# A change to a kernel

A Trainium2 kernel in Tile. Each change is traced through the code before it is run; then its result is given, and at the end why.

## The inputs

From the reference program:

~~~python
D_MODEL = 1024
BATCH = 1
SEQ = 512
DEPTH = 1
N_HEADS = 4
HEAD_DIM = D_MODEL // 8
MIX_W = N_HEADS * HEAD_DIM
N_BRANCH = 3
CHUNK = 64
GLA_RANK = 16
GLA_TAU = 16
CONV_K = 4
D_FF = 4 * D_MODEL
EPS = 1e-6
kernel_name = 'hybrid_mlstm_gla_gdn_block'
_first_inputs = setup_inputs
_narrow_inputs = setup_inputs
~~~

The reference program's inputs, by name, type and shape:

~~~text
x: float32 [1, 512, 1024]
w_in: float32 [1, 1024, 9248]
b_if: float32 [1, 8]
w_gla_lr: float32 [1, 16, 512]
b_gla: float32 [1, 512]
conv_gdn: float32 [1, 4, 1536]
a_log: float32 [1, 4]
dt_bias: float32 [1, 4]
g_norm_mix: float32 [1, 1024]
g_norm_mlp: float32 [1, 1024]
g_head_mlstm: float32 [1, 512]
g_head_gla: float32 [1, 512]
g_head_gdn: float32 [1, 512]
w_up: float32 [1, 3, 512, 1024]
w_out: float32 [1, 1024, 1024]
w_mlp_in: float32 [1, 1024, 4096]
w_mlp_out: float32 [1, 4096, 1024]
g_final: float32 [1024]
~~~

## The kernel

This version passes the check below.

~~~python
from contextlib import ExitStack
import concourse.bass as bass
import concourse.tile as tile
from concourse import mybir
from concourse._compat import with_exitstack
F32 = mybir.dt.float32
F32R = mybir.dt.float32r
I32 = mybir.dt.int32
U8 = mybir.dt.uint8
AF = mybir.ActivationFunctionType
ALU = mybir.AluOpType
P = 128
D = 1024
S = 512
H = 4
NC = 4
MW = 512
DFF = 4096
EPS = 1e-6
NEG = -1.0e30
NSLOT = 47
SLOTN = 516
NTMP = 5
NWARM = 10
C_ID, C_M0, C_M1, C_SGN, C_LV, C_N = 0, 128, 256, 384, 385, 449
P_GMIX, P_GMLP, P_GM, P_GL, P_GD, P_BGLA, P_CONV, P_BIAS, P_ALOG, P_N = 0, 8, 16, 20, 24, 28, 32, 80, 81, 82
T_DK, T_DV, T_DQ, T_MQ, T_MK, T_LQ, T_LK, T_GATE = 0, 2, 4, 6, 8, 10, 12, 14
G_DZ, G_MV, G_MO, G_LV, G_LR = 0, 1, 2, 3, 4
class Stream:
    def __init__(self):
        self.t = 0.0
        self.done = {}
        self.sides = []
    def cost(self, us):
        self.t += us
    def mark(self, key, lat=2.0):
        self.done[key] = self.t + lat
    def add(self, gen):
        self.sides.append([gen, 0.0, None])
    def poll(self):
        again = True
        while again:
            again = False
            for sd in list(self.sides):
                gen, ready, need = sd
                if need is not None:
                    if not all(k in self.done for k in need):
                        continue
                    ready = sd[1] = max(ready, max(self.done[k] for k in need))
                    sd[2] = None
                if ready > self.t:
                    continue
                try:
                    y = next(gen)
                except StopIteration:
                    self.sides.remove(sd)
                    continue
                if isinstance(y, tuple):
                    sd[2] = y
                else:
                    sd[1] = self.t + y
                again = True
                break
    def drain(self, key):
        while key not in self.done:
            self.t += 0.5
            self.poll()
            assert self.sides or key in self.done, key
        self.t = max(self.t, self.done[key])
@with_exitstack
def hybrid_block(ctx, tc, xT, w_cm, w_tm, w_sc, w_up, w_out, w_mi, w_mo, w_lr, prm, cst, g_fin, out, dbg=None):
    nc = tc.nc
    cp = ctx.enter_context(tc.tile_pool(name="cp", bufs=1))
    wp = ctx.enter_context(tc.tile_pool(name="wp", bufs=3))
    sp = ctx.enter_context(tc.tile_pool(name="sp", bufs=NSLOT))
    ep = ctx.enter_context(tc.tile_pool(name="ep", bufs=1))
    tp = ctx.enter_context(tc.tile_pool(name="tp", bufs=2))
    gp = ctx.enter_context(tc.tile_pool(name="gp", bufs=4, space=bass.MemoryType.PSUM))
    mp = ctx.enter_context(tc.tile_pool(name="mp", bufs=4, space=bass.MemoryType.PSUM))
    st = Stream()
    ctx.enter_context(tc.manual_schedule(engines={mybir.EngineType.PE}))
    def slot(name, dt=F32, n=S):
        return sp.tile([P, SLOTN], dt, name=name, tag="s")[:, :n]
    def tmp(name, dt=F32):
        return ep.tile([P, S], dt, name=name, tag="e", bufs=NTMP)
    def gps(name):
        return gp.tile([P, 512], F32, name=name, tag="g")
    def mps(name):
        return mp.tile([P, 512], F32, name=name, tag="m")
    def small(name, n, dt=F32, bufs=4):
        return tp.tile([P, n], dt, name=name, tag=f"t{n}", bufs=bufs)
    def h4(t):
        return t.rearrange("p (a b) -> p a b", a=4)
    def bc(col, n=P):
        return col.unsqueeze(2).broadcast_to([col.shape[0], col.shape[1], n])
    def blk(i, w=P):
        return slice(i * w, (i + 1) * w)
    def mm(o, a, b, start=True, stop=True):
        nc.tensor.matmul(o, a, b, start=start, stop=stop)
        st.cost(max(0.056, o.shape[-1] / 600.0))
    def tr(o, a, idn=None):
        nc.tensor.transpose(o, a, ident if idn is None else idn)
        st.cost(max(0.056, o.shape[-1] / 1200.0))
    def mm3(ps, ah, al, bh, bl, first, last):
        nc.tensor.matmul(ps, al, bh, start=first, stop=False)
        nc.tensor.matmul(ps, ah, bl, start=False, stop=False)
        nc.tensor.matmul(ps, ah, bh, start=False, stop=last)
        st.cost(3 * max(0.109, ps.shape[-1] / 2360.0))
    def rsqrt(o, v, n):
        i = small("rs_i", n, I32)
        t = small("rs_t", n)
        y = i.bitcast(F32)
        nc.vector.tensor_single_scalar(i, v.bitcast(I32), 1, op=ALU.logical_shift_right)
        nc.vector.tensor_scalar(i, i, -1.0, float(0x5F3759DF), op0=ALU.mult, op1=ALU.add)
        for k in range(3):
            nc.vector.tensor_mul(t, y, y)
            nc.vector.scalar_tensor_tensor(t, t, -0.5, v, op0=ALU.mult, op1=ALU.mult)
            nc.vector.scalar_tensor_tensor(o if k == 2 else y, t, 1.5, y, op0=ALU.add, op1=ALU.mult)
    def behind(*engines):
        es = ExitStack()
        for g in engines:
            last = next((i for i in reversed(nc.cur_bb.bb.instructions) if i.engine == g.engine), None)
            if last is not None:
                es.enter_context(tc.issue_after(last))
        return es
    cs = cp.tile([P, C_N], F32, name="cs")
    pr = cp.tile([P, P_N], F32, name="pr")
    nc.gpsimd.dma_start(pr, prm)
    nc.gpsimd.dma_start(cs[:, :C_LV], cst[:, :C_LV])
    ident = cs[:, C_ID:C_ID + P]
    ones = cp.tile([P, 1], F32, name="ones")
    nc.vector.memset(ones, 1.0)
    xh = cp.tile([P, 8, S], F32R, name="uh", tag="uh")
    xl = cp.tile([P, 8, S], F32R, name="ul", tag="ul")
    xk, vh, vl = [], [], []
    onem = slot("onem", n=P)
    nc.vector.memset(onem, 1.0)
    def token_sums(pss, sums):
        for t in range(4):
            mm(pss[:, t:t + 1], sums[:, blk(t)], ones)
    pss = mps("pss")
    rc = cp.tile([P, 4], F32, name="rc")
    for i in range(NWARM):
        mm(pss[:, P:2 * P], onem, onem)
    def gen_u():
        acc = slot("xacc")
        for k in range(8):
            yield (f"x{k}",)
            sq = tmp(f"xsq{k}") if k else acc
            nc.scalar.activation(sq, xk[k], AF.Square)
            if k:
                nc.gpsimd.tensor_add(acc, acc, sq)
        yield 4.45
        token_sums(pss, acc)
        v = small("v4", 4)
        nc.vector.tensor_scalar(v, pss[:, :4], 1.0 / D, EPS, op0=ALU.mult, op1=ALU.add)
        rsqrt(rc, v, 4)
        for t in range(4):
            nc.gpsimd.tensor_mul(mv[t][:, :, :P], mv[t][:, :, :P], bc(rc[:, t:t + 1].broadcast_to([P, 4])))
        dg = tmp("dg")
        for t in range(4):
            nc.vector.tensor_scalar_mul(dg[:, blk(t)], ident, rc[:, t:t + 1])
        yield 4.79
        prb = mps("prb")
        for t in range(4):
            mm(prb[:, blk(t)], onem, dg[:, blk(t)])
        rb = slot("rb")
        nc.scalar.copy(rb, prb)
        for k in range(8):
            uf = tmp(f"uf{k}")
            nc.vector.scalar_tensor_tensor(uf, xk[k], pr[:, P_GMIX + k:P_GMIX + k + 1], rb, op0=ALU.mult, op1=ALU.mult)
            nc.scalar.copy(xh[:, k], uf)
            nc.vector.tensor_sub(xl[:, k], uf, xh[:, k].bitcast(F32))
        st.mark("u")
    def load_w(src, name):
        a, b = src.shape[1], src.shape[2]
        r = wp.tile([P, a, b], F32, name=name + "r", tag="raw")
        nc.sync.dma_start(r, src)
        h_ = wp.tile([P, a, b], F32R, name=name + "h", tag="wh")
        l_ = wp.tile([P, a, b], F32R, name=name + "l", tag="wl")
        nc.scalar.copy(h_, r)
        nc.vector.tensor_sub(l_, r, h_.bitcast(F32))
        return h_, l_
    def load_w1(src, name):
        r = slot(name + "r")
        nc.sync.dma_start(r, src)
        h_, l_ = slot(name + "h", F32R), slot(name + "l", F32R)
        nc.scalar.copy(h_, r)
        nc.vector.tensor_sub(l_, r, h_.bitcast(F32))
        return h_, l_
    def proj_cm(idx, name, evac):
        for j in range(2):
            wh, wl = load_w(w_cm[2 * idx + j], f"{name}{j}")
            ps = gps(f"{name}p{j}")
            for k in range(8):
                mm3(ps, wh[:, k], wl[:, k], xh[:, k], xl[:, k], k == 0, k == 7)
                st.poll()
            evac(j, ps)
        st.mark(name)
    def proj_tm(g, name, evac, fromv=False):
        pss = [gps(f"{name}p{t}") for t in range(4)]
        for half in range(2):
            for q in range(2):
                wh, wl = load_w(w_tm[g, 2 * half + q], f"{name}{half}{q}")
                for t in range(4):
                    for kk in range(2):
                        k = half * 4 + q * 2 + kk
                        ah, al = (vh[k], vl[k]) if fromv else (xh[:, k], xl[:, k])
                        mm3(pss[t], ah[:, blk(t)], al[:, blk(t)], wh[:, kk], wl[:, kk], k == 0, k == 7)
                    if half and q:
                        evac(t, pss[t])
                    st.poll()
        st.mark(name)
    def silu2_to(dst, ps, name):
        sg = tmp(name)
        nc.scalar.activation(sg, ps, AF.Tanh, scale=0.5)
        nc.vector.scalar_tensor_tensor(dst, sg, 1.0, ps, op0=ALU.add, op1=ALU.mult)
    def softplus_(yt, nm):
        e = tmp(nm + "e")
        nc.scalar.activation(e, yt, AF.Abs)
        nc.scalar.activation(e, e, AF.Exp, scale=-1.0)
        ln = tmp(nm + "ln")
        nc.scalar.activation(ln, e, AF.Ln, bias=1.0)
        w = tmp(nm + "w")
        nc.vector.tensor_scalar(w, e, 1.0, -1.0, op0=ALU.add, op1=ALU.add)
        nc.gpsimd.tensor_sub(e, e, w)
        nc.gpsimd.tensor_add(ln, ln, e)
        nc.vector.scalar_tensor_tensor(yt, yt, 0.0, ln, op0=ALU.max, op1=ALU.add)
    def branch_out(tok, gcol, nm, res):
        for h in range(4):
            ps = mps(f"{nm}o{h}")
            for c in range(4):
                tr(ps[:, blk(c)], tok[c][:, blk(h)])
            g = pr[:, gcol + h:gcol + h + 1]
            hh = slot(f"{nm}hh{h}", F32R)
            hl = slot(f"{nm}hl{h}", F32R)
            nc.scalar.mul(hh, ps, g)
            nc.vector.scalar_tensor_tensor(hl, ps, g, hh.bitcast(F32), op0=ALU.mult, op1=ALU.subtract)
            res.append((hh, hl))
            yield 0.0
        st.mark(nm, 12.29)
    mv, smo = [None] * 4, [None] * 4
    def mv_evac(t, ps):
        v = slot(f"mv{t}", n=516).rearrange("p (h d) -> p h d", h=4)
        nc.gpsimd.memset(v[:, :, P:P + 1], 1.0)
        nc.scalar.copy(v[:, :, :P], h4(ps))
        mv[t] = v
    def smo_evac(t, ps):
        smo[t] = slot(f"smo{t}")
        nc.scalar.activation(smo[t], ps, AF.Sigmoid, scale=rc[:, t:t + 1])
    st.add(gen_u())
    pmv = [gps(f"mvp{t}") for t in range(4)]
    for k in range(8):
        x_ = slot(f"xk{k}")
        nc.sync.dma_start(x_, xT[k])
        g = pr[:, P_GMIX + k:P_GMIX + k + 1]
        h_, l_ = slot(f"vh{k}", F32R), slot(f"vl{k}", F32R)
        nc.scalar.mul(h_, x_, g)
        nc.vector.scalar_tensor_tensor(l_, x_, g, h_.bitcast(F32), op0=ALU.mult, op1=ALU.subtract)
        xk.append(x_)
        vh.append(h_)
        vl.append(l_)
        wh, wl = load_w1(w_tm[G_MV, k // 2, :, k % 2], f"mv{k}")
        for t in range(4):
            mm3(pmv[t], h_[:, blk(t)], l_[:, blk(t)], wh, wl, k == 0, k == 7)
        st.mark(f"x{k}", 1.25)
        st.poll()
    for t in range(4):
        mv_evac(t, pmv[t])
    st.mark("mv")
    with behind(nc.sync):
        proj_tm(G_MO, "mo", smo_evac, fromv=True)
    st.drain("u")
    wsh, wsl = load_w(w_sc, "sc")
    psc = gps("psc")
    for k in range(8):
        mm3(psc, wsh[:, k], wsl[:, k], xh[:, k], xl[:, k], k == 0, k == 7)
        st.poll()
    nc.scalar.dma_start(cs[:, C_LV:], cst[:, C_LV:])
    st.mark("sc")
    rows = slot("rows", F32R)
    col = cp.tile([P, 4, 4, 4], F32, name="col")
    b_c, B_c, a_c, lb_c = (col[:, :, g].rearrange("p c h -> p h c") for g in range(4))
    cw = cp.tile([P, 7, 16], F32, name="cw")
    def hc(i):
        return cw[:, i].rearrange("p (h c) -> p h c", h=4)
    NB, BETA, NBE, ENM, EKT, RK, RQ = range(7)
    bl = cp.tile([P, 16], F32, name="bl")
    ebl = cp.tile([P, 16], F32, name="ebl")
    eb = cp.tile([P, 16], F32, name="eb")
    scr = nc.dram_tensor("scr_rows", (12, S), F32, kind="Internal").ap()
    em = [[None, None] for _ in range(4)]
    def gen_scalars():
        yield ("sc",)
        nc.scalar.copy(rows[:96], psc[:96])
        nc.vector.tensor_sub(rows[32:64], psc[32:64], rows[32:64].bitcast(F32))
        y = tmp("scy")
        nc.vector.tensor_scalar(y, psc, pr[:, P_BIAS:P_BIAS + 1], cs[:, C_SGN:C_SGN + 1], op0=ALU.add, op1=ALU.mult)
        li = tmp("li")
        nc.vector.tensor_copy(li[64:68], y[64:68])
        softplus_(y, "sc")
        scl = small("scl", 1)
        nc.scalar.activation(scl, pr[:, P_ALOG:P_ALOG + 1], AF.Exp)
        nc.vector.tensor_scalar(y, y, scl, -1.0, op0=ALU.mult, op1=ALU.mult)
        csum = tmp("csum")
        nc.gpsimd.memset(csum, 0.0)
        one = ones.broadcast_to([P, S])
        nc.vector.tensor_tensor_scan(csum[32:36], one[32:36], y[32:36], 0.0, op0=ALU.mult, op1=ALU.add)
        for c in range(4):
            nc.vector.tensor_tensor_scan(csum[0:4, blk(c)], one[0:4, :P], y[0:4, blk(c)], 0.0, op0=ALU.mult, op1=ALU.add)
        nc.vector.tensor_sub(csum[64:68], li[64:68], csum[32:36])
        nc.vector.tensor_copy(csum[96:100], y[96:100])
        crow = tmp("crow")[0:4]
        nc.vector.tensor_add(crow, csum[0:4], csum[96:100])
        mrow = tmp("mrow")
        nc.vector.tensor_tensor_scan(mrow[64:68], csum[64:68], csum[64:68], 0.0, op0=ALU.max, op1=ALU.max)
        nmrow = tmp("nmrow")
        nc.vector.tensor_scalar_mul(nmrow[64:68], mrow[64:68], -1.0)
        nc.sync.dma_start(scr[0:4], csum[0:4])
        nc.sync.dma_start(scr[4:8], crow)
        nc.sync.dma_start(scr[8:12], nmrow[64:68])
        yield 19.2
        pcol = mps("pcol")
        for c in range(4):
            tr(pcol[:, blk(c)], csum[:, blk(c)])
        nc.vector.tensor_copy(col, pcol.rearrange("p (c g r) -> p c g r", c=4, g=4)[:, :, :, 0:4])
        pcm = mps("pcm")
        for c in range(4):
            tr(pcm[:, blk(c, 4)], mrow[64:68, blk(c)], cs[64:68, C_ID + 64:C_ID + 68])
        nc.vector.tensor_scalar_mul(hc(NB), b_c, -1.0)
        nc.scalar.activation(hc(BETA), lb_c, AF.Exp)
        nc.scalar.activation(eb.rearrange("p (h c) -> p h c", h=4), b_c, AF.Exp)
        t16 = small("t16", 16)
        t44 = t16.rearrange("p (h c) -> p h c", h=4)
        nc.vector.tensor_add(t44, lb_c, b_c)
        nc.scalar.activation(hc(NBE), t44, AF.Exp)
        nc.vector.tensor_scalar_mul(cw[:, NBE], cw[:, NBE], -1.0)
        t16 = small("t16", 16)
        t44 = t16.rearrange("p (h c) -> p h c", h=4)
        nc.vector.tensor_add(t44, B_c, pcm[:, :16].rearrange("p (c h) -> p h c", c=4))
        nc.scalar.activation(hc(ENM), t44, AF.Exp, scale=-1.0)
        msk = cs[:, C_M0:C_M0 + 256].rearrange("p (o a b) -> p o a b", o=1, a=2).broadcast_to([P, 2, 2, P])
        for h in range(4):
            for u in range(2):
                e = slot(f"em{h}{u}").rearrange("p (c a b) -> p c a b", c=2, a=2)
                for i in range(2):
                    nc.sync.dma_start(e[:, :, i, :], scr[4 * i + h, blk(u, 256)].rearrange("(c t) -> c t", c=2).partition_broadcast(P))
                nc.vector.tensor_copy(bl[:, 4 * h + 2 * u:4 * h + 2 * u + 2], e[:, :, 0, P - 1])
                nc.gpsimd.tensor_add(e, e, msk)
                em[h][u] = e
        nc.scalar.activation(ebl, bl, AF.Exp)
        t16 = small("t16", 16)
        nc.vector.tensor_add(t16, bl, cw[:, NB])
        nc.scalar.activation(cw[:, EKT], t16, AF.Exp)
        st.mark("cols", 8.28)
    st.add(gen_scalars())
    kc, vc, qc = [None] * 4, [None] * 4, [None] * 4
    def conv_evac(which, dst, h0):
        def f(j, ps):
            h = h0 + j
            w = lambda i: pr[:, P_CONV + (which * 4 + h) * 4 + i:P_CONV + (which * 4 + h) * 4 + i + 1]
            a = slot(f"cv{which}{h}")
            nc.scalar.mul(a, ps, w(3))
            for d in (1, 2, 3):
                nc.vector.scalar_tensor_tensor(a[:, d:], ps[:, :S - d], w(3 - d), a[:, d:], op0=ALU.mult, op1=ALU.add)
            sg = tmp("cvs")
            nc.scalar.activation(sg, a, AF.Sigmoid)
            nc.gpsimd.tensor_mul(a, a, sg)
            dst[h] = a
            st.mark(f"cv{which}{h}", 17.0)
        return f
    knh, knT, bvh = [None] * 4, [None] * 4, [None] * 4
    def gen_k(h):
        yield (f"cv1{h}", "cols")
        pk = mps(f"pk{h}")
        for c in range(4):
            tr(pk[:, blk(c)], kc[h][:, blk(c)])
        ssk = small("ssk", 4)
        for c in range(4):
            sq = small("sqk", P)
            nc.scalar.activation(sq, pk[:, blk(c)], AF.Square, accum_out=ssk[:, c:c + 1])
        v4 = small("v4", 4)
        nc.vector.tensor_scalar_add(v4, ssk, EPS)
        rsqrt(cw[:, RK, blk(h, 4)], v4, 4)
        k_ = slot(f"kn{h}")
        nc.vector.tensor_mul(h4(k_), h4(pk), bc(cw[:, RK, blk(h, 4)]))
        knh[h] = k_
        yield 10.0
        pk = mps(f"pkt{h}")
        for c in range(4):
            tr(pk[:, blk(c)], k_[:, blk(c)])
        t = slot(f"knT{h}")
        nc.scalar.copy(t, pk)
        knT[h] = t
        st.mark(f"kn{h}", 3.6)
        nc.gpsimd.tensor_mul(h4(k_), h4(k_), bc(cw[:, EKT, blk(h, 4)]))
    def gen_v(h):
        yield (f"cv2{h}", "cols")
        pv = mps(f"pv{h}")
        for c in range(4):
            tr(pv[:, blk(c)], vc[h][:, blk(c)])
        t = slot(f"bv{h}")
        nc.vector.tensor_mul(h4(t), h4(pv), bc(cw[:, BETA, blk(h, 4)]))
        bvh[h] = t
    ub = slot("ub")
    ub4 = ub.rearrange("p (c h t) -> p c h t", c=4, h=4)
    def gen_q(h):
        yield (f"cv0{h}", f"kn{h}")
        for u in range(2):
            for c in range(2):
                nc.scalar.activation(em[h][u][:, c], em[h][u][:, c], AF.Exp, bias=cw[:, NB, h * 4 + 2 * u + c:h * 4 + 2 * u + c + 1])
        for u in range(2):
            pg = mps(f"pg{h}{u}")
            for cc in range(2):
                c = u * 2 + cc
                kk = knT[h][:, blk(c)]
                mm(pg[:, cc * 256:cc * 256 + P], kk, qc[h][:, blk(c)])
                mm(pg[:, cc * 256 + P:cc * 256 + 256], kk, kk)
            ev = em[h][u].rearrange("p c a b -> p (c a b)")
            nc.vector.tensor_mul(ev, ev, pg)
            for i in range(4):
                sl = blk(i, 32)
                (nc.vector if u else nc.gpsimd).tensor_scalar_mul(ub4[sl, 2 * u:2 * u + 2, h, :], em[h][u][sl, :, 1, sl], -1.0)
        st.mark(f"pg{h}", 0.49)
    def gen_rq():
        yield tuple(f"pg{h}" for h in range(4))
        yield 52.75
        ssq = tp.tile([P, 16], F32, name="ssq", bufs=1)
        for h in range(4):
            pq = mps(f"pqt{h}")
            for c in range(4):
                tr(pq[:, blk(c)], qc[h][:, blk(c)])
            for c in range(4):
                nc.scalar.activation(small("sqk", P), pq[:, blk(c)], AF.Square, accum_out=ssq[:, 4 * h + c:4 * h + c + 1])
            yield 13.12
        nc.vector.tensor_scalar(ssq, ssq, float(P), float(P) * EPS, op0=ALU.mult, op1=ALU.add)
        rsqrt(cw[:, RQ], ssq, 16)
        st.mark("rq")
    dz = [None] * 4
    hdT = []
    def gen_gdn():
        yield tuple(f"pg{h}" for h in range(4)) + ("cv22", "cv23")
        scu = nc.dram_tensor("scr_u", (4, 32, 16, 32), F32, kind="Internal").ap()
        scx = nc.dram_tensor("scr_x", (4, 16, 32, 32), F32, kind="Internal").ap()
        Z = tp.tile([64, 32, 32], F32, name="Z", bufs=1)
        nc.sync.dma_start(scu.rearrange("i s c t -> (i s) (c t)"), ub)
        for i in range(4):
            nc.sync.dma_start(Z[blk(i, 16)], scu[i].rearrange("s c t -> c s t"))
        Zf = Z.rearrange("p a b -> p (a b)")
        tm = tp.tile([64, 256], F32, name="tmU", bufs=1)
        with behind(nc.gpsimd):
            for s in range(30, 0, -1):
                n = 31 - s
                t_ = tm[:, :s * n].rearrange("p (a b) -> p a b", a=s)
                nc.gpsimd.tensor_mul(t_, Z[:, 0:s, s:s + 1].broadcast_to([64, s, n]), Z[:, s:s + 1, s + 1:].broadcast_to([64, s, n]))
                nc.gpsimd.tensor_add(Z[:, 0:s, s + 1:], Z[:, 0:s, s + 1:], t_)
            nc.gpsimd.memset(Zf[:, ::33], 1.0)
        nc.sync.dma_start(scx.rearrange("i c s t -> (i c) (s t)"), Zf)
        xb = slot("xb")
        for i in range(4):
            nc.sync.dma_start(xb[blk(i, 32)].rearrange("p (c t) -> p c t", c=16), scx[i].rearrange("c s t -> s c t"))
        xb4 = xb.rearrange("p (c h t) -> p c h t", c=4, h=4)
        yield 50.0
        xn = slot("xn")
        xn4 = xn.rearrange("p (c h t) -> p c h t", c=4, h=4)
        with behind(nc.vector, nc.gpsimd):
            nc.vector.transpose(xn, xb)
            for h in range(4):
                for i in range(4):
                    for u in range(2):
                        (nc.vector if u else nc.gpsimd).tensor_copy(em[h][u][blk(i, 32), :, 1, blk(i, 32)], xb4[blk(i, 32), 2 * u:2 * u + 2, h, :])
        yield 13.8
        pY = mps("pY")
        for c in range(4):
            for h in range(4):
                o = blk(c * 4 + h, 32)
                for i in (0, 2):
                    mm(pY[blk(i + 1, 32), o], em[h][c // 2][blk(i, 32), c % 2, 1, blk(i + 1, 32)], xn4[blk(i, 32), c, h, :])
        Yt = slot("Yt")
        for i in (1, 3):
            nc.vector.tensor_scalar_mul(Yt[blk(i, 32)], pY[blk(i, 32)], -1.0)
        yield 6.88
        pZ = mps("pZ")
        pT = mps("pT")
        for c in range(4):
            for h in range(4):
                o = blk(c * 4 + h, 32)
                e = em[h][c // 2][:, c % 2, 1]
                for i in (0, 2):
                    mm(pZ[blk(i, 32), o], Yt[blk(i + 1, 32), o], e[blk(i + 1, 32), blk(i + 1, 32)])
                mm(pT[32:64, o], e[32:64, 32:64], Yt[32:64, o])
        Tn = [slot(f"Tn{u}").rearrange("p (a t) -> p a t", a=8) for u in range(2)]
        for u in range(2):
            us = blk(u, 256)
            nc.gpsimd.memset(Tn[u][0:32, :, 32:64], 0.0)
            nc.vector.tensor_copy(Tn[u][0:32, :, 0:32], xn[0:32, us].rearrange("p (a t) -> p a t", a=8))
            nc.vector.tensor_copy(Tn[u][32:64, :, 32:64], xn[32:64, us].rearrange("p (a t) -> p a t", a=8))
            nc.vector.tensor_copy(Tn[u][32:64, :, 0:32], pT[32:64, us].rearrange("p (a t) -> p a t", a=8))
        for i in (0, 2):
            z4 = pZ[blk(i, 32)].rearrange("p (c h t) -> p c h t", c=4, h=4)
            for h in range(4):
                for u in range(2):
                    nc.scalar.copy(em[h][u][blk(i, 32), :, 1, blk(i + 1, 32)], z4[:, 2 * u:2 * u + 2, h])
        yield 1.79
        for half in range(2):
            pY = mps("pY2")
            for c in range(2):
                for h in range(4):
                    mm(pY[64:128, blk(c * 4 + h, 64)], em[h][half][0:64, c, 1, 64:128], Tn[half][0:64, c * 4 + h, :])
            nc.vector.tensor_scalar_mul(Tn[half][64:128], pY[64:128].rearrange("p (a t) -> p a t", a=8), -1.0)
        yield 4.35
        for half in range(2):
            pZ = mps("pZ2")
            for c in range(2):
                for h in range(4):
                    mm(pZ[0:64, blk(c * 4 + h, 64)], Tn[half][64:128, c * 4 + h, :], em[h][half][64:128, c, 1, 64:128])
            z4 = pZ[0:64].rearrange("p (c h t) -> p c h t", c=2, h=4)
            for h in range(4):
                nc.scalar.copy(em[h][half][0:64, :, 1, 64:128], z4[:, :, h])
        yield 19.76
        yield ("dz", "rq")
        Sst = None
        hd = []
        for c in range(4):
            if c:
                pk = mps(f"pks{c}")
                for h in range(4):
                    mm(pk[:, blk(h)], knT[h][:, blk(c)], Sst[:, blk(h)])
                r_ = slot(f"r{c}")
                for h in range(4):
                    nc.vector.scalar_tensor_tensor(r_[:, blk(h)], pk[:, blk(h)], cw[:, NBE, h * 4 + c:h * 4 + c + 1], bvh[h][:, blk(c)],
                                                   op0=ALU.mult, op1=ALU.add)
                pq = mps(f"pqs{c}")
                for h in range(4):
                    mm(pq[:, blk(h)], qc[h][:, blk(c)], Sst[:, blk(h)])
                oq = tmp(f"oq{c}")
                for h in range(4):
                    nc.scalar.mul(oq[:, blk(h)], pq[:, blk(h)], eb[:, h * 4 + c:h * 4 + c + 1])
                yield 4.93
            pn = mps(f"pvn{c}")
            for h in range(4):
                mm(pn[:, blk(h)], em[h][c // 2][:, c % 2, 1], r_[:, blk(h)] if c else bvh[h][:, blk(0)])
            vn = slot(f"vn{c}")
            nc.scalar.copy(vn, pn)
            yield 2.45
            if c < 3:
                pu = mps(f"pu{c}")
                for h in range(4):
                    mm(pu[:, blk(h)], knh[h][:, blk(c)], vn[:, blk(h)])
                Sn = slot(f"S{c}")
                if c:
                    for h in range(4):
                        nc.vector.scalar_tensor_tensor(Sn[:, blk(h)], Sst[:, blk(h)], ebl[:, h * 4 + c:h * 4 + c + 1], pu[:, blk(h)],
                                                       op0=ALU.mult, op1=ALU.add)
                else:
                    nc.scalar.copy(Sn, pu)
                Sst = Sn
            po = mps(f"po{c}")
            for h in range(4):
                mm(po[:, blk(h)], em[h][c // 2][:, c % 2, 0], vn[:, blk(h)])
            o_ = tmp(f"o{c}")
            if c:
                nc.vector.tensor_add(o_, oq, po)
            else:
                nc.scalar.copy(o_, po)
            ss = small("sso", 4)
            for h in range(4):
                sq = small("sqk", P)
                nc.scalar.activation(sq, o_[:, blk(h)], AF.Square, scale=cw[:, RQ, h * 4 + c:h * 4 + c + 1], accum_out=ss[:, h:h + 1])
            v4 = small("v4", 4)
            nc.vector.tensor_scalar(v4, ss, 4.0 / P, 4.0 * EPS, op0=ALU.mult, op1=ALU.add)
            f4 = small("f4", 4)
            rsqrt(f4, v4, 4)
            nc.vector.tensor_mul(f4, f4, hc(RQ)[:, :, c])
            for h in range(4):
                nc.vector.scalar_tensor_tensor(dz[c][:, blk(h)], o_[:, blk(h)], f4[:, h:h + 1], dz[c][:, blk(h)], op0=ALU.mult, op1=ALU.mult)
            hd.append(dz[c])
            if dbg is not None:
                nc.sync.dma_start(dbg["hd"][blk(c)], hd[c])
            yield 7.39
        yield 12.94
        yield from branch_out(hd, P_GD, "hd", hdT)
    for h in range(4):
        st.add(gen_k(h))
        st.add(gen_v(h))
        st.add(gen_q(h))
    st.add(gen_rq())
    st.add(gen_gdn())
    for i in range(2):
        proj_cm(T_DK + i, f"dk{i}", conv_evac(1, kc, 2 * i))
        proj_cm(T_DQ + i, f"dq{i}", conv_evac(0, qc, 2 * i))
        proj_cm(T_DV + i, f"dv{i}", conv_evac(2, vc, 2 * i))
    mq, mk = [None] * 4, [None] * 4
    def keep(dst, h0, nm, scale=None):
        def f(j, ps):
            t = slot(f"{nm}{h0 + j}")
            if scale is None:
                nc.scalar.copy(t, ps)
            else:
                nc.scalar.mul(t, ps, scale)
            dst[h0 + j] = t
        return f
    hmT = []
    mss = cp.tile([P, 16], F32, name="mss")
    def gen_mlstm(h):
        yield ("mv", "mo", f"mk{h // 2}", "cols") + ((f"mqk{h - 1}",) if h else ())
        nm = ep.tile([P, S], F32, name=f"nm{h}", tag="nm", bufs=3)
        nc.sync.dma_start(nm, scr[8 + h].partition_broadcast(P))
        md = ep.tile([P, S], F32, name=f"md{h}", tag="nm", bufs=3)
        nc.vector.tensor_add(h4(md), h4(nm), cs[:, C_M0:C_M0 + P].rearrange("p (o b) -> p o b", o=1).broadcast_to([P, 4, P]))
        yield 5.0
        pt = []
        for j in range(4):
            e = ep.tile([P, S], F32, name=f"me{h}{j}", tag="me", bufs=5)
            bias = a_c[:, h, j:j + 1]
            with behind(nc.scalar):
                nc.scalar.activation(e[:, blk(j)], md[:, blk(j)], AF.Exp, bias=bias)
            if j < 3:
                nc.scalar.activation(e[:, (j + 1) * P:], nm[:, (j + 1) * P:], AF.Exp, bias=bias)
            pq = mps(f"mqk{h}{j}")
            mm(pq[:, j * P:], mk[h][:, blk(j)], mq[h][:, j * P:])
            nc.vector.tensor_mul(e[:, j * P:], e[:, j * P:], pq[:, j * P:])
            pt.append(e)
            yield 0.75
        st.mark(f"mqk{h}", 0.0)
        yield 1.23
        for t2 in range(2):
            pn = mps(f"mn{h}{t2}")
            n2 = pn[:, :2 * (P + 1)].rearrange("p (t d) -> p t d", t=2)
            for tt in range(2):
                t = 2 * t2 + tt
                for j in range(t + 1):
                    mm(n2[:, tt], pt[j][:, blk(t)], mv[j][:, h, :], start=(j == 0), stop=(j == t))
            den = n2[:, :, P]
            d2 = small("d2", 2)
            nc.vector.tensor_scalar_mul(d2, den, -1.0)
            nc.vector.tensor_max(d2, d2, den)
            nc.vector.tensor_max(d2, d2, cw[:, ENM, h * 4 + 2 * t2:h * 4 + 2 * t2 + 2])
            r2 = small("r2", 2)
            nc.vector.reciprocal(r2, d2)
            for tt in range(2):
                t = 2 * t2 + tt
                nc.vector.scalar_tensor_tensor(smo[t][:, blk(h)], n2[:, tt, :P], r2[:, tt:tt + 1], smo[t][:, blk(h)], op0=ALU.mult, op1=ALU.mult)
                nc.scalar.activation(small("sqk", P), smo[t][:, blk(h)], AF.Square, accum_out=mss[:, 4 * t + h:4 * t + h + 1])
            yield 0.0
        st.mark(f"mn{h}", 5.03)
    def gen_mfin():
        yield tuple(f"mn{h}" for h in range(4))
        hm = smo
        nc.vector.tensor_scalar(mss, mss, 1.0 / P, EPS, op0=ALU.mult, op1=ALU.add)
        f16 = small("f16", 16)
        rsqrt(f16, mss, 16)
        for t in range(4):
            (nc.vector if t % 2 else nc.gpsimd).tensor_mul(h4(hm[t]), h4(hm[t]), bc(f16[:, blk(t, 4)]))
            if dbg is not None:
                nc.sync.dma_start(dbg["hm"][blk(t)], hm[t])
        yield 3.5
        yield from branch_out(hm, P_GM, "hm", hmT)
    for h in range(4):
        st.add(gen_mlstm(h))
    st.add(gen_mfin())
    def dz_evac(t, ps):
        dz[t] = slot(f"dz{t}")
        silu2_to(dz[t], ps, "dzs")
    for i in range(2):
        proj_cm(T_MQ + i, f"mq{i}", keep(mq, 2 * i, "mqs", float(P) ** -0.5))
        proj_cm(T_MK + i, f"mk{i}", keep(mk, 2 * i, "mks"))
    proj_tm(G_DZ, "dz", dz_evac)
    lq, lk, lv, lr = [None] * 4, [None] * 4, [None] * 4, [None] * 4
    lsum = cp.tile([P, 16], F32, name="lsum")
    elt = cp.tile([P, 16], F32, name="elt")
    lAT, lqe, lkt = [None] * 4, [None] * 4, [None] * 4
    hlT = []
    lrw = slot("lrw", F32R)
    def lmask(i):
        m = cs[:, C_LV + i * 16:C_LV + (i + 1) * 16].bitcast(U8)
        L = 8 >> i
        return m.rearrange("p (o n l) -> p o n l", o=1, l=L).broadcast_to([P, 4, 64 // L, L])
    def gen_gla(h):
        yield ("lv", f"lk{h // 2}") + ((f"la{h - 1}",) if h else ()) + ((f"lA{h - 3}",) if h > 2 else ())
        if h == 0:
            lrr = tmp("lrr")
            nc.sync.dma_start(lrr[:96], w_lr)
            nc.scalar.copy(lrw[:96], lrr[:96])
            nc.vector.tensor_sub(lrw[64:96], lrr[64:96], lrw[64:96].bitcast(F32))
            yield 3.75
        pz = mps(f"pz{h}")
        mm(pz, lrw[:96, blk(h)], rows[:96])
        yb = tmp(f"lb{h}")
        nc.vector.tensor_scalar(yb, pz, pr[:, P_BGLA + h:P_BGLA + h + 1], -1.0, op0=ALU.add, op1=ALU.mult)
        softplus_(yb, "lg")
        nc.vector.tensor_scalar_mul(yb, yb, -1.0 / 16.0)
        b = ep.tile([P, S], F32, name=f"lbs{h}", tag="nm", bufs=3)
        for c in range(4):
            nc.vector.tensor_tensor_scan(b[:, blk(c)], ones.broadcast_to([P, P]), yb[:, blk(c)], 0.0, op0=ALU.mult, op1=ALU.add)
        nc.vector.tensor_copy(lsum[:, blk(h, 4)], h4(b)[:, :, P - 1])
        nc.scalar.activation(elt[:, blk(h, 4)], lsum[:, blk(h, 4)], AF.Exp)
        qe_ = slot(f"lqe{h}")
        nc.scalar.activation(qe_[:, P:], b[:, P:], AF.Exp)
        nc.gpsimd.tensor_mul(qe_[:, P:], qe_[:, P:], lq[h][:, P:])
        ke_ = tmp(f"lke{h}")
        for c in range(3):
            nc.scalar.activation(ke_[:, blk(c)], b[:, blk(c)], AF.Exp, scale=-1.0, bias=lsum[:, 4 * h + c:4 * h + c + 1])
        nc.vector.tensor_mul(ke_[:, :3 * P], ke_[:, :3 * P], lk[h][:, :3 * P])
        lqe[h] = qe_
        st.mark(f"la{h}", 9.0)
        yield 17.0
        At = slot(f"lAT{h}")
        A4 = h4(At)
        nc.gpsimd.memset(At, 0.0)
        lAT[h] = At
        pk = mps(f"lpk{h}")
        for c in range(3):
            tr(pk[:, blk(c)], ke_[:, blk(c)])
        lkt[h] = slot(f"lkt{h}")
        nc.scalar.copy(lkt[h][:, :3 * P], pk[:, :3 * P])
        for li_, L in enumerate((64, 32, 16, 8, 4, 2, 1)):
            nb = S // (2 * L)
            b3 = b.rearrange("p (n x) -> p n x", x=2 * L)
            w = ep.tile([P, S], F32, name=f"lw{h}", tag="me", bufs=5)
            w3 = w.rearrange("p (n x) -> p n x", x=2 * L)
            k3 = lk[h].rearrange("p (n x) -> p n x", x=2 * L)
            q3 = lq[h].rearrange("p (n x) -> p n x", x=2 * L)
            nc.gpsimd.tensor_sub(w3[:, :, :L + 1], b3[:, :, L:L + 1].broadcast_to([P, nb, L + 1]), b3[:, :, :L + 1])
            if L > 1:
                nc.gpsimd.tensor_sub(w3[:, :, L + 1:], b3[:, :, L + 1:], b3[:, :, L:L + 1].broadcast_to([P, nb, L - 1]))
            nc.scalar.activation(w, w, AF.Exp)
            q_ = q3[:, :, L:]
            if L > 1:
                wq = ep.tile([P, 256], F32, name=f"lwq{h}", tag="mq", bufs=4).rearrange("p (n l) -> p n l", l=L)
                nc.vector.tensor_mul(wq, w3[:, :, L:], q_)
                q_ = wq
            nc.vector.tensor_mul(w3[:, :, :L + 1], w3[:, :, :L + 1], k3[:, :, :L + 1])
            pl = mps(f"ll{h}{L}")
            p4 = pl[:, :256].rearrange("p (c n l) -> p c n l", c=4, l=L)
            nh = 64 // L
            if L >= 16:
                for c in range(4):
                    for i in range(nh):
                        o = c * P + i * 2 * L
                        mm(p4[i * 2 * L:i * 2 * L + L + 1, c, i], w[:, o:o + L + 1], q_[:, c * nh + i])
                if L == 64:
                    for c in range(4):
                        mm(pl[0:1, 256 + c:257 + c], lk[h][:, c * P:c * P + 1], lq[h][:, c * P:c * P + 1])
                    nc.vector.tensor_copy(A4[0:1, :, 0:1], pl[0:1, 256:260].unsqueeze(2))
                for i in range(nh):
                    r0 = i * 2 * L
                    nc.vector.tensor_copy(A4[r0:r0 + L + 1, :, r0 + L:r0 + 2 * L], p4[r0:r0 + L + 1, :, i])
            else:
                for c in range(4):
                    mm(p4[:, c], w[:, blk(c)], q_[:, c * nh:(c + 1) * nh])
                nc.vector.copy_predicated(At.rearrange("p (c n x) -> p c n x", c=4, x=2 * L)[:, :, :, L:], lmask(li_ - 3), p4)
            yield 3.2
        st.mark(f"lA{h}", 8.84)
    lss = cp.tile([P, 16], F32, name="lss")
    def gen_lfin():
        yield ("lr",) + tuple(f"lA{h}" for h in range(4))
        Sst = None
        for c in range(4):
            if c < 3:
                pu = mps(f"lu{c}")
                for h in range(4):
                    mm(pu[:, blk(h)], lkt[h][:, blk(c)], lv[c][:, blk(h)])
                Sn = slot(f"lS{c}")
                if c:
                    for h in range(4):
                        nc.vector.scalar_tensor_tensor(Sn[:, blk(h)], Sst[:, blk(h)], elt[:, h * 4 + c:h * 4 + c + 1], pu[:, blk(h)],
                                                       op0=ALU.mult, op1=ALU.add)
                else:
                    nc.scalar.copy(Sn, pu)
            po = mps(f"lo{c}")
            for h in range(4):
                mm(po[:, blk(h)], lAT[h][:, blk(c)], lv[c][:, blk(h)], start=True, stop=(c == 0))
                if c:
                    mm(po[:, blk(h)], lqe[h][:, blk(c)], Sst[:, blk(h)], start=False, stop=True)
            Sst = Sn
            for h in range(4):
                nc.scalar.activation(small("sqk", P), po[:, blk(h)], AF.Square, accum_out=lss[:, 4 * c + h:4 * c + h + 1])
            nc.vector.tensor_mul(lr[c], lr[c], po)
            yield 0.0
        nc.vector.tensor_scalar(lss, lss, 4.0 / P, 4.0 * EPS, op0=ALU.mult, op1=ALU.add)
        f16 = small("f16", 16)
        rsqrt(f16, lss, 16)
        for c in range(4):
            (nc.vector if c % 2 else nc.gpsimd).tensor_mul(h4(lr[c]), h4(lr[c]), bc(f16[:, blk(c, 4)]))
            if dbg is not None:
                nc.sync.dma_start(dbg["hl"][blk(c)], lr[c])
        yield 6.15
        yield from branch_out(lr, P_GL, "hl", hlT)
    yt, yh, yl = [None] * 8, [None] * 8, [None] * 8
    def merge(bi, n, hT, key):
        for dp in range(4):
            sgs = [None, None]
            def gate_evac(j, ps):
                sgs[j] = slot(f"sg{n}{dp}{j}")
                nc.scalar.activation(sgs[j], ps, AF.Tanh, scale=0.5)
            proj_cm(T_GATE + n * 4 + dp, f"gt{n}{dp}", gate_evac)
            if dp == 0:
                st.drain(key)
            uh, ul = load_w(w_up[n, dp], f"ups{n}{dp}")
            for j in range(2):
                d = dp * 2 + j
                ps = gps(f"upp{n}{d}")
                for k in range(4):
                    mm3(ps, uh[:, k, blk(j)], ul[:, k, blk(j)], hT[k][0], hT[k][1], k == 0, k == 3)
                    st.poll()
                sg = sgs[j]
                nc.vector.scalar_tensor_tensor(sg, sg, 1.0, ps, op0=ALU.add, op1=ALU.mult)
                if bi == 0:
                    yt[d] = sg
                elif bi == 1:
                    nc.gpsimd.tensor_add(yt[d], yt[d], sg)
                else:
                    nc.vector.tensor_add(yt[d], yt[d], sg)
                    yh[d] = slot(f"yh{d}", F32R)
                    yl[d] = slot(f"yl{d}", F32R)
                    nc.scalar.mul(yh[d], yt[d], 0.5)
                    nc.vector.scalar_tensor_tensor(yl[d], yt[d], 0.5, yh[d].bitcast(F32), op0=ALU.mult, op1=ALU.subtract)
    merge(0, 0, hmT, "hm")
    def lv_evac(t, ps):
        lv[t] = slot(f"lv{t}")
        nc.scalar.copy(lv[t], ps)
    def lr_evac(t, ps):
        lr[t] = slot(f"lr{t}")
        silu2_to(lr[t], ps, "lrs")
    for h in range(4):
        st.add(gen_gla(h))
    st.add(gen_lfin())
    proj_tm(G_LV, "lv", lv_evac)
    for i in range(2):
        proj_cm(T_LQ + i, f"lq{i}", keep(lq, 2 * i, "lqs", float(P) ** -0.5))
        proj_cm(T_LK + i, f"lk{i}", keep(lk, 2 * i, "lks"))
    merge(1, 2, hdT, "hd")
    proj_tm(G_LR, "lr", lr_evac)
    merge(2, 1, hlT, "hl")
    x2T = [None] * 8
    uh2 = cp.tile([P, 8, S], F32R, name="uh2", tag="uh")
    ul2 = cp.tile([P, 8, S], F32R, name="ul2", tag="ul")
    x2 = [[None, None] for _ in range(4)]
    pss2 = mps("pss2")
    r2c = cp.tile([P, 4], F32, name="r2c")
    def gen_x2():
        acc = slot("x2acc")
        for d in range(8):
            yield (f"x2T{d}",)
            sq = tmp(f"x2sq{d}") if d else acc
            nc.scalar.activation(sq, x2T[d], AF.Square)
            if d:
                nc.gpsimd.tensor_add(acc, acc, sq)
            if d == 7:
                yield 32.75
                token_sums(pss2, acc)
            if d % 4 == 3:
                hf = d // 4
                for t in range(4):
                    ps = mps(f"x2p{t}{hf}")
                    for j in range(4):
                        tr(ps[:, blk(j)], x2T[4 * hf + j][:, blk(t)])
                    x2[t][hf] = slot(f"x2{t}{hf}")
                    nc.scalar.copy(x2[t][hf], ps)
                    yield 10.29
        v = small("v4", 4)
        nc.vector.tensor_scalar(v, pss2[:, :4], 1.0 / D, EPS, op0=ALU.mult, op1=ALU.add)
        nc.vector.reciprocal(r2c, v)
        st.mark("r2c")
    st.add(gen_x2())
    for d in range(8):
        wh, wl = load_w(w_out[d], f"wo{d}")
        xr = tmp(f"xr{d}")
        nc.sync.dma_start(xr, xT[d])
        ps = gps(f"wop{d}")
        for k in range(8):
            mm3(ps, wh[:, k], wl[:, k], yh[k], yl[k], k == 0, k == 7)
            st.poll()
        x2T[d] = slot(f"x2T{d}")
        nc.vector.tensor_add(x2T[d], xr, ps)
        g = pr[:, P_GMLP + d:P_GMLP + d + 1]
        nc.scalar.mul(uh2[:, d], x2T[d], g)
        nc.vector.scalar_tensor_tensor(ul2[:, d], x2T[d], g, uh2[:, d].bitcast(F32), op0=ALU.mult, op1=ALU.subtract)
        st.mark(f"x2T{d}", 1.14)
    NG = 8
    gf = [None, None]
    def mlp_in(g):
        hs_ = []
        for i in range(4):
            wh, wl = load_w(w_mi[g * 4 + i], f"mi{g}{i}")
            ps = gps(f"mip{g}{i}")
            for k in range(8):
                mm3(ps, wh[:, k], wl[:, k], uh2[:, k], ul2[:, k], k == 0, k == 7)
                st.poll()
            rl = tmp("rl")
            nc.scalar.activation(rl, ps, AF.Relu)
            a_h = slot("ah", F32R)
            a_l = slot("al", F32R)
            nc.scalar.activation(a_h, rl, AF.Square)
            nc.vector.tensor_mul(rl, rl, rl)
            nc.vector.tensor_sub(a_l, rl, a_h.bitcast(F32))
            hs_.append((a_h, a_l))
        return hs_
    def mlp_out(g, hs_):
        last = g == NG - 1
        wts = []
        for hf in range(2):
            w_ = []
            for i in range(2):
                if last and hf:
                    w_ += [load_w1(w_mo[g, hf, i, :, kk], f"mo{g}{hf}{i}{kk}") for kk in range(2)]
                else:
                    wh, wl = load_w(w_mo[g, hf, i], f"mo{g}{hf}{i}")
                    w_ += [(wh[:, kk], wl[:, kk]) for kk in range(2)]
            wts.append(w_)
        if last:
            for hf, t, c0, n in [(hf, t, 0, 512) for hf in range(2) for t in range(3)] + [(0, 3, 0, 512), (1, 3, 0, 256), (1, 3, 256, 256)]:
                cl = slice(c0, c0 + n)
                ps = gps(f"mop{g}{t}{hf}{c0}")[:, :n]
                for k in range(4):
                    mm3(ps, hs_[k][0][:, blk(t)], hs_[k][1][:, blk(t)], wts[hf][k][0][:, cl], wts[hf][k][1][:, cl], k == 0, k == 3)
                o = x2[t][hf][:, cl]
                nc.vector.scalar_tensor_tensor(o, ps, r2c[:, t:t + 1], o, op0=ALU.mult, op1=ALU.add)
                square_of(t, o)
                if hf and c0 + n == 512:
                    finish(t)
            return
        for hf in range(2):
            for t in range(4):
                ps = gps(f"mop{g}{t}{hf}")
                for k in range(4):
                    mm3(ps, hs_[k][0][:, blk(t)], hs_[k][1][:, blk(t)], wts[hf][k][0], wts[hf][k][1], k == 0, k == 3)
                nc.vector.scalar_tensor_tensor(x2[t][hf], ps, r2c[:, t:t + 1], x2[t][hf], op0=ALU.mult, op1=ALU.add)
    fss = cp.tile([P, 12], F32, name="fss")
    nsq = [0] * 4
    def square_of(t, o):
        sq = tmp("fsq")[:, :o.shape[-1]]
        nc.scalar.activation(sq, o, AF.Square, accum_out=fss[:, 3 * t + nsq[t]:3 * t + nsq[t] + 1])
        nsq[t] += 1
        if nsq[t] == 1:
            nc.gpsimd.tensor_mul(o, o, gf[0])
    def finish(t):
        nc.gpsimd.tensor_mul(x2[t][1], x2[t][1], gf[1])
        f = fss[:, 3 * t:3 * t + 3]
        v, s, y, h = (small(f"f{n}", 1) for n in "vsyh")
        nc.vector.tensor_scalar(v, f[:, 0:1], f[:, 1:2], D * EPS, op0=ALU.add, op1=ALU.add)
        if nsq[t] == 3:
            nc.vector.tensor_add(v, v, f[:, 2:3])
        nc.scalar.activation(s, v, AF.Sqrt)
        nc.vector.reciprocal(y, s)
        nc.vector.tensor_scalar(h, y, y, v, op0=ALU.mult, op1=ALU.mult)
        nc.vector.tensor_scalar(h, h, -0.5, 1.5, op0=ALU.mult, op1=ALU.add)
        for hf in range(2):
            nc.vector.tensor_scalar(x2[t][hf], x2[t][hf], y, h, op0=ALU.mult, op1=ALU.mult)
            (nc.scalar if hf else nc.sync).dma_start(out[blk(t), blk(hf, 512)], x2[t][hf])
    prev = mlp_in(0)
    for g in range(1, NG):
        cur = mlp_in(g)
        if g == 1:
            st.drain("r2c")
        if g == NG - 1:
            gf = [slot(f"gf{hf}") for hf in range(2)]
            for hf in range(2):
                nc.sync.dma_start(gf[hf], g_fin[blk(hf, 512)].partition_broadcast(P))
                nc.gpsimd.tensor_scalar_mul(gf[hf], gf[hf], float(D) ** 0.5)
        mlp_out(g - 1, prev)
        prev = cur
    mlp_out(NG - 1, prev)
_INS = ['xT', 'w_cm', 'w_tm', 'w_sc', 'w_up', 'w_out', 'w_mi', 'w_mo', 'w_lr', 'prm', 'cst', 'g_fin']
def _consts():
    import numpy as np
    c = np.zeros((P, C_N), np.float32)
    i = np.arange(P)
    c[:, C_ID:C_ID + P] = np.eye(P)
    s, t = i[:, None], i[None, :]
    c[:, C_M0:C_M0 + P] = np.where(t >= s, 0.0, NEG)
    c[:, C_M1:C_M1 + P] = np.where(t > s, 0.0, NEG)
    lv = np.zeros((P, 4, 64), np.uint8)
    for n, L in enumerate((8, 4, 2, 1)):
        m = np.arange(64)[None, :]
        t2 = m // L * 2 * L + L + m % L
        lv[:, n] = (s // (2 * L) == t2 // (2 * L)) & ((s % (2 * L) < L) | ((s == t2) & (m % L == 0)))
    c[:, C_LV:C_LV + 64] = lv.reshape(P, 256).view(np.float32)
    c[:, C_SGN] = 1.0
    c[32:36, C_SGN] = -1.0
    c[96:100, C_SGN] = -1.0
    return c
def _layout(inp):
    import numpy as np
    f = lambda n: np.asarray(inp[n])
    w = f('w_in')[0]
    o = dict(mq=0, mk=512, mv=1024, mo=1536, mi=2048, mf=2052, lq=2056, lk=2568, lv=3080, lr=3592, llr=4104,
             dq=4120, dk=4632, dv=5144, dz=5656, db=6168, da=6172, gates=6176)
    cm = lambda c0, n: w[:, c0:c0 + n].reshape(8, P, n // P, P).transpose(2, 1, 0, 3)
    w_cm = np.concatenate([cm(o[k], MW) for k in ('dk', 'dv', 'dq', 'mq', 'mk', 'lq', 'lk')] + [cm(o['gates'], 3 * D)])
    w_tm = np.stack([w[:, o[k]:o[k] + MW].reshape(4, 2, P, MW).transpose(0, 2, 1, 3) for k in ('dz', 'mv', 'mo', 'lv', 'lr')])
    sc = np.concatenate([w[:, o['da']:o['da'] + 4], w[:, o['llr']:o['llr'] + 16], w[:, o['mf']:o['mf'] + 4],
                         w[:, o['mi']:o['mi'] + 4], w[:, o['db']:o['db'] + 4]], axis=1)
    w_sc = np.zeros((P, 8, P), np.float32)
    for d0, s0, n in ((0, 0, 20), (32, 20, 4), (36, 4, 16), (64, 24, 4), (68, 4, 16), (96, 28, 4)):
        w_sc[:, :, d0:d0 + n] = sc.reshape(8, P, 32).transpose(1, 0, 2)[:, :, s0:s0 + n]
    w_up = f('w_up')[0].reshape(3, 4, P, 4, 256).transpose(0, 3, 2, 1, 4)
    w_out = f('w_out')[0].reshape(8, P, 8, P).transpose(2, 1, 0, 3)
    w_mi = f('w_mlp_in')[0].reshape(8, P, 32, P).transpose(2, 1, 0, 3)
    w_mo = f('w_mlp_out')[0].reshape(8, 2, 2, P, 2, 512).transpose(0, 4, 1, 3, 2, 5)
    w_lr = np.zeros((96, MW), np.float32)
    for r in (4, 36, 68):
        w_lr[r:r + 16] = f('w_gla_lr')[0]
    p = np.zeros((P, P_N), np.float32)
    p[:, P_GMIX:P_GMIX + 8] = f('g_norm_mix')[0].reshape(8, P).T
    p[:, P_GMLP:P_GMLP + 8] = f('g_norm_mlp')[0].reshape(8, P).T
    p[:, P_GM:P_GM + 4] = f('g_head_mlstm')[0].reshape(4, P).T
    p[:, P_GL:P_GL + 4] = f('g_head_gla')[0].reshape(4, P).T
    p[:, P_GD:P_GD + 4] = f('g_head_gdn')[0].reshape(4, P).T
    p[:, P_BGLA:P_BGLA + 4] = f('b_gla')[0].reshape(4, P).T
    p[:, P_CONV:P_CONV + 48] = f('conv_gdn')[0].reshape(4, 12, P).transpose(2, 1, 0).reshape(P, 48)
    p[0:4, P_BIAS] = f('dt_bias')[0]
    p[32:36, P_BIAS] = f('b_if')[0, 4:]
    p[64:68, P_BIAS] = f('b_if')[0, :4]
    p[0:4, P_ALOG] = f('a_log')[0]
    d = dict(xT=f('x')[0].T.reshape(8, P, S), w_cm=w_cm, w_tm=w_tm, w_sc=w_sc, w_up=w_up, w_out=w_out, w_mi=w_mi, w_mo=w_mo,
             w_lr=w_lr, prm=p, cst=_consts(), g_fin=f('g_final'))
    return {k: np.ascontiguousarray(v) for k, v in d.items()}
def kernel(**inputs):
    import concourse.bacc as bacc
    from concourse.bass_utils import run_bass_kernel_spmd
    nc = bacc.Bacc("TRN2", target_bir_lowering=False, num_devices=1)
    lay = _layout(inputs)
    arrays, args = {}, []
    for name in _INS:
        a = lay[name]
        arrays[f"in_{name}_dram"] = a
        args.append(nc.dram_tensor(f"in_{name}_dram", a.shape, mybir.dt.from_np(a.dtype), kind="ExternalInput").ap())
    o = nc.dram_tensor("out_0_dram", (S, D), F32, kind="ExternalOutput").ap()
    with tile.TileContext(nc) as tc:
        hybrid_block(tc, *args, o)
    r = run_bass_kernel_spmd(nc, [arrays], core_ids=[0])
    return r.results[0]["out_0_dram"].reshape(1, S, D)
~~~

## The check

Each version is built for the chip and then run in the instruction-level simulator with its race detector on. The run must end, and the outputs must be finite and agree with the reference within bounds. A version can fail by a data race, a semaphore race, a deadlock, NaN or inf, wrong values, a read of memory that it has not written, or a refusal by the build. The simulator fills memory that was never written with NaN and refuses most reads of bytes that still belong to an earlier tile. Tile gives a tile its slot at its first write; tiles of one tag take their slots in the order in which the code first writes them, while other ready work may be reordered; a deadlock over slots is found when the kernel is built.

## Change 1, to the kernel above

~~~diff
--- before.py
+++ after.py
@@ -18,8 +18,7 @@
 DFF = 4096
 EPS = 1e-6
 NEG = -1.0e30
-NSLOT = 47
-SLOTN = 516
+NSLOT = 43
 NTMP = 5
 NWARM = 10
 C_ID, C_M0, C_M1, C_SGN, C_LV, C_N = 0, 128, 256, 384, 385, 449
@@ -80,7 +79,7 @@
     st = Stream()
     ctx.enter_context(tc.manual_schedule(engines={mybir.EngineType.PE}))
     def slot(name, dt=F32, n=S):
-        return sp.tile([P, SLOTN], dt, name=name, tag="s")[:, :n]
+        return sp.tile([P, S], dt, name=name, tag="s")[:, :n]
     def tmp(name, dt=F32):
         return ep.tile([P, S], dt, name=name, tag="e", bufs=NTMP)
     def gps(name):
@@ -241,7 +240,7 @@
         st.mark(nm, 12.29)
     mv, smo = [None] * 4, [None] * 4
     def mv_evac(t, ps):
-        v = slot(f"mv{t}", n=516).rearrange("p (h d) -> p h d", h=4)
+        v = cp.tile([P, 516], F32, name=f"mv{t}").rearrange("p (h d) -> p h d", h=4)
         nc.gpsimd.memset(v[:, :, P:P + 1], 1.0)
         nc.scalar.copy(v[:, :, :P], h4(ps))
         mv[t] = v
~~~

### Trace

1. Hunks in order.
- `NSLOT` 47 → 43 and `SLOTN` removed: pool `sp`, tag "s", loses four slots.
- `slot()` allocates `[P, S]`, 512 columns instead of 516.
- `mv_evac` takes `mv{t}` from `cp` (`bufs=1`) as `[P, 516]` fp32 instead of from tag "s".

2. Shapes. The remaining `slot` calls use `n=S` or `n=P` (`onem`). The only `n=516` call was `mv`, and `SLOTN` had no other use. Views such as `Tn` (8×64) and `em` (2×2×128) need 512 columns and fit.

3. Space. Before: 47 × 2064 = 97008 B, or 47 × 2080 = 97760 B with 32-byte padding. After: 43 × 2048 = 88064, plus at most 4 × 2080 = 8320, giving 96384 B. The total falls under either rounding.

4. Writers of `mv[t]`. `memset(v[:, :, P:P + 1], 1.0)` and `scalar.copy(v[:, :, :P], h4(ps))` cover all 4 × 129 = 516 columns before the scaling in `gen_u` and the matmuls in `gen_mlstm`. GpSimd on SBUF is legal. No unwritten byte is read.

5. Do the four `mv` tiles share one `cp` slot? The call gives `name=f"mv{t}"` and no tag. If the default tag came from the variable `v`, `mv1` would wait for the release of `mv0`. That release needs `gen_mlstm`, which also reads `mv1`, so a deadlock would follow. The name is likely the tag, though the printed code does not settle it. `xh` is created with `name="uh", tag="uh"`, and `uh2` needs an explicit `tag="uh"` to share with it. The new names mv0 to mv3 differ from each other and from every other `cp` name (`mss`, `lss`, `rc`, `col`, and so on). The builder's default-tag line is not printed; on the names printed, there are four separate slots.

6. Slot count while `mv` is live. `mv` used to occupy four of 47 slots, from `mv_evac` to the last matmul of `gen_mlstm(3)`. The other tiles had 43 then and have 43 now. That phase is unchanged.

7. Before `mv_evac`: `onem`, `xacc`, 8×(xk, vh, vl) = 24, plus `load_w1` tiles. Per k, r dies after its `tensor_sub`, and h and l die after that k's four `mm3`. Live demand is about 26 + 3, then `smo` 4 and `rb` 1, near 34. Writing all 24 weight tiles would reach 50. The later ones wait for releases that depend only on earlier PE work, so no cycle forms.

8. After `gen_mlstm`, capacity drops from 47 to 43. PE order is fixed by `manual_schedule`, so a slot that a PE instruction needs, directly or through its operands, and that only a later PE instruction frees would deadlock. Live tiles are counted by phase.
- `merge(0)`: the GDN set is em 8, knh 4, knT 4, bvh 4, qc 4, dz 4 = 28. With hmT 8 and `yt` up to 8, that is 44 if GDN is fully live at the end of the merge. This count exceeds 43 and has to be resolved in stream time.

9. Stream time. `mm3` at 512 columns costs 3 × 0.217 = 0.65, so `proj_cm` and each half of `proj_tm` cost 10.4.
- With `dk0` starting at 0, `dv1` ends at about 65–70 including side work. `cv03` is marked near 52 + 17, so the `pg` marks land near 75.
- `gen_gdn` starts near 82 (`cv23` + 17). Its yields 50 + 13.8 + 6.9 + 1.8 + 4.4 + 19.8, plus fp32 matmul costs, bring the recurrence to about 190. It runs about 15–20 per chunk and ends near 255.
- Main stream: four mq/mk projections and `dz` (62 plus side costs, roughly 40) end near 170. `merge(0)` takes 4 × 15.6 = 62 plus side costs and spans about 170–255.
- The recurrence therefore overlaps the merge, and the GDN set dies near its end.

10. Late `merge(0)`, dp = 3. GDN 28, hmT 8, six `yt` plus two gates, and transient r, vn, S (about 3) give roughly 47 if chunk 3 has not started.
- In chunk 3, knh is dead after `pu2`. knT, qc and bvh die at `pks3`, `pqs3` and `r3`. `em[h][0]` is dead after chunk 1.
- Correction to step 8: from chunk 2 on, em counts 4. At dp = 2–3 (time ≥ 215, chunk 2) the sum is 24 + 8 + 6..8 + r, vn, two S (4) = 42–44. At dp = 1 (chunk 0–1) it is 28 + 8 + 4 + 3 = 43.
- These sums sit at the limit. The exact peak depends on poll order that this estimate resolves only to a few microseconds.

11. Later phases.
- GLA with `merge(1)`: yt 8, hdT 8, lv, lq, lk 12, lqe/lAT/lkt up to 12, lrw, `rows`, gates 2 give up to 44. `rows` is also live in step 10 and adds one there. `lq`/`lk` die per head as `lAT` completes, and head 3 waits for `lA0`, so about 41.
- `merge(2)` and the output projection: yh/yl 16, x2T 8, x2 8, acc 1 = 33.
- MLP: x2 8, activations 16, gf 2, `load_w1` 12 = 38.

12. Weighing. Shapes, space and writers close. The possible fault met first is a slot deadlock at build, in `merge(0)` where the estimate is 42–45 against 43. The shared-tag reading of step 5 is a smaller risk. Neither is certain. The merge-phase count, with `rows` included, reaches or passes 43 at two points under a fixed PE order, so a deadlock is the likelier forecast.

Verdict before the run: it deadlocks (chance of passing: 45 in 100).

### Result

The version deadlocked.

~~~text
DeadlockException: Deadlock detected!
Tile vn1_2796 (needed by I-2797, InstTensorCopy from kernel.py::543) is waiting for a slot of tag 's' of pool 'sp' (bufs=43); all of that tag's slots are held by S0_2644, bv0_1058, bv1_1140, bv2_1463, bv3_1503, cv00_715, cv01_754, cv02_1154, cv03_1224, dz0_2105, dz1_2134, dz2_2150, dz3_2166, em00_796, em01_801, em10_806, em11_811, em20_816, em21_821, em30_826, em31_831, hmhh0_2430, hmhh1_2439, hmhh2_2448, hmhh3_2457, hmhl0_2431, hmhl1_2440, hmhl2_2449, hmhl3_2458, kn0_923, kn1_954, kn2_1207, kn3_1280, knT0_1036, knT1_1044, knT2_1320, knT3_1389, rows_562, sg000_2390, sg001_2518, sg010_2599, sg0 [cut]
Tile ups03h_3035 (needed by I-3037, InstTensorCopy from kernel.py::180) is waiting for a slot of tag 'wh' of pool 'wp' (bufs=3); all of that tag's slots are held by gt030h_2895, gt031h_2948, ups02h_2861.
Tile lv10r_3195 (needed by I-3196, InstDMACopy from kernel.py::177) is waiting for a slot of tag 'raw' of pool 'wp' (bufs=3); all of that tag's slots are held by lv00r_3071, lv01r_3121, ups03r_3033.
If the tiles on a line above must be live at the same time, raise bufs= for their tag or give some of them another tag.
  line 1030, in kernel: with tile.TileContext(nc) as tc:
~~~

## Trying a fix

Steps 9, 10 and 12 found this fault: a slot deadlock in `merge(0)`. `vn1` waits on tag 's' with `bufs=43`; 38 printed holders are `S0`, the GDN and `hm` tiles and `rows`, and likely five gates fill the cut list. The dead `mv` storage must serve this recurrence.

~~~diff
--- before.py
+++ after.py
@@ -240,6 +240,8 @@
         st.mark(nm, 12.29)
     mv, smo = [None] * 4, [None] * 4
+    def wide(name, n=S):
+        return cp.tile([P, 516], F32, name=name, tag="mv", bufs=4)[:, :n]
     def mv_evac(t, ps):
-        v = cp.tile([P, 516], F32, name=f"mv{t}").rearrange("p (h d) -> p h d", h=4)
+        v = wide(f"mv{t}", n=516).rearrange("p (h d) -> p h d", h=4)
         nc.gpsimd.memset(v[:, :, P:P + 1], 1.0)
         nc.scalar.copy(v[:, :, :P], h4(ps))
@@ -526,5 +528,5 @@
                 for h in range(4):
                     mm(pk[:, blk(h)], knT[h][:, blk(c)], Sst[:, blk(h)])
-                r_ = slot(f"r{c}")
+                r_ = wide(f"r{c}")
                 for h in range(4):
                     nc.vector.scalar_tensor_tensor(r_[:, blk(h)], pk[:, blk(h)], cw[:, NBE, h * 4 + c:h * 4 + c + 1], bvh[h][:, blk(c)],
@@ -540,5 +542,5 @@
             for h in range(4):
                 mm(pn[:, blk(h)], em[h][c // 2][:, c % 2, 1], r_[:, blk(h)] if c else bvh[h][:, blk(0)])
-            vn = slot(f"vn{c}")
+            vn = wide(f"vn{c}")
             nc.scalar.copy(vn, pn)
             yield 2.45
@@ -547,5 +549,5 @@
                 for h in range(4):
                     mm(pu[:, blk(h)], knh[h][:, blk(c)], vn[:, blk(h)])
-                Sn = slot(f"S{c}")
+                Sn = wide(f"S{c}")
                 if c:
                     for h in range(4):
~~~

The four wide slots cost no new space. They take `r`, `vn` and `S`, at most three live at once, so tag 's' holds 37 plus gates; six gates still fit before `po1` frees four `em` tiles. The `hmhh` tiles precede `S0_2644`, so the `mv` readers should precede `vn0`. Risks are the zero margin at a sixth gate, the gates' exact order, and a later phase that the deadlock hid. Chance of passing: 83 in 100.

The patched version passed the check.

The run confirms that 43 slots of tag 's' and the four `mv` slots together carry the whole kernel; it ran in the simulator, not on a chip. The patch cures the fault and gives up no part of the change, though `vn`, `S` and `r` now share slots. It was tested only whole, so the need for each moved tile is unproven. "must serve this recurrence" is false: the message also allows a higher `bufs=`. Of the five gates, the message prints `sg000`, `sg001` and `sg010` in full and the start of a fourth name, `sg0`; only the rest of the cut list was inferred from `bufs=43`.

## Why change 1 failed

Tiles of one tag that must be live together cannot outnumber its `bufs`: the rule comes from the message. In the passing kernel the four `mv` slots were free again after `gen_mlstm`, so the recurrence in `merge(0, 0, hmT, "hm")` had 47 slots of tag "s"; the change left 43, with the PE order still fixed.

On a chip. The build stops while the instructions are being ordered, so no program exists and nothing reaches a chip.

The trace in hindsight. Steps 8 and 10 located the slot shortage in `merge(0)`, though on estimated stream times (step 9), without fixing the point.

Step 10: "At dp = 2–3 (time ≥ 215, chunk 2)" is false. Chunk 1 was still running, likely at dp = 2, with all 8 `em` tiles held. Step 10 also counted `r` as live together with `vn` and both S tiles, but `r1` is not among the printed holders: it dies at the `pvn` matmuls that `vn` is copied from. Steps 8 and 10 left `rows` out of their sums; steps 11 and 12 added it.

Step 5 rested on an unprinted tag rule. The failing run settles it: the `hm` tiles exist, so `mv0` to `mv3` did not share one slot. The patched version names a tag with `bufs=4` and no longer rests on that rule. Step 11's "up to 44" for GLA did not bind: the patched version passed with 43 slots of tag "s" in that phase, as its "about 41" expects.

To carry over. When short-lived tiles move out of a shared tag and `bufs` is cut by their number, recount the tag's live tiles in the phases before those tiles were first written and after they died, when other tiles could use their slots. With PE order fixed, count at each first write, including long-lived singles and old-plus-new state pairs.
